# A change to a kernel

A Trainium2 kernel in raw Bass. Each change is traced through the code before it is run; then its result is given, and at the end why.

## The inputs

From the reference program:

~~~python
D_MODEL = 1024
BATCH = 1
SEQ = 512
DEPTH = 2
GRID_W = 64
CTX_LEN = 256
HEAD_DIM = 64
N_Q_HEADS = 8
N_KV_HEADS = 2
GQA_GROUP = N_Q_HEADS // N_KV_HEADS
ATTN_WIDTH = N_Q_HEADS * HEAD_DIM
KV_WIDTH = N_KV_HEADS * HEAD_DIM
CONV_GROUPS = 4
CONV_WIDTH = CONV_GROUPS * 64
CONV_K = 3
FOURIER_GROUPS = 4
FOURIER_GROUP_DIM = 64
FOURIER_WIDTH = FOURIER_GROUPS * FOURIER_GROUP_DIM
N_BRANCHES = 3
D_FF = 4 * D_MODEL
Q_BLOCK = 128
ROPE_THETA = 10000.0
ROPE_HALF = HEAD_DIM // 2
EPS = 1e-6
N_MOD = 6
OFF_B = 0
OFF_C = OFF_B + CONV_WIDTH
OFF_X = OFF_C + CONV_WIDTH
OFF_F = OFF_X + CONV_WIDTH
OFF_Q = OFF_F + FOURIER_WIDTH
OFF_K = OFF_Q + ATTN_WIDTH
OFF_V = OFF_K + KV_WIDTH
OFF_G = OFF_V + KV_WIDTH
IN_WIDTH = OFF_G + N_BRANCHES * D_MODEL
N_EVEN = (DEPTH + 1) // 2
N_ODD = DEPTH // 2
CONF_WIDTH = D_MODEL // 2
CONF_KERNEL = 31
LRU_WIDTH = D_MODEL // 2
LRU_HEADS = 8
LRU_HEAD_DIM = LRU_WIDTH // LRU_HEADS
LRU_CONV = 4
LRU_C = 8.0
AB_OUT = CONF_WIDTH + LRU_WIDTH
def setup_inputs(seed=0):
    out = dict(first_inputs(seed))
    for name, value in second_inputs(seed + 1).items():
        if name != "x":
            out[name + "_2"] = value
    return out
def setup_inputs(seed=0):
    import zlib
    import numpy as np
    out = dict(_drawn_inputs(seed))
    spreads = {}
    factors = {'ctx': 2.874,
     'g_q': 8.0,
     'g_k': 8.0,
     'conf_ln_b_2': 3.896,
     'lru_b_a_2': 22.341,
     'lru_b_x_2': 8.0}
    for name, (base, spread) in spreads.items():
        noise = np.random.default_rng([zlib.crc32(name.encode()), seed]).standard_normal(out[name].shape)
        drawn = base * np.exp(spread * noise) if base else spread * noise
        out[name] = __import__('jax').numpy.asarray(drawn.astype(out[name].dtype))
    for name, factor in factors.items():
        out[name] = (out[name] * factor).astype(out[name].dtype)
    return out
~~~

## The kernel

This version passes the check below. Parts that the changes do not touch are left out, as marked.

~~~python
import itertools
from contextlib import ExitStack
import numpy as np
import concourse.bass as bass
from concourse import mybir
F32 = mybir.dt.float32
F32R = mybir.dt.float32r
ALU = mybir.AluOpType
ACT = mybir.ActivationFunctionType
AX_X = mybir.AxisListType.X
P = 128
D = 1024
KB = D // P
SEQ = 512
CTX = 256
DEPTH = 2
HEAD = 64
N_HEADS = 8
N_MOD = 6
# ... lines 20 to 22 left out
R = 4
TILE = KB * P
# ... lines 25 to 82 left out
VCOL, N_VCOL = vector_columns()
def plan():
    steps, at = [], 0
    def add(kind, n, layer=0, stream="main"):
# ... lines 87 to 122 left out
def stream_tiles(w):
    out = []
    def cols(m, first, n):
        part = m[:, first:first + n * P].reshape(KB, P, n, P)
# ... lines 127 to 135 left out
    def mix(length):
        half, kts = length // 2, length // 2 // P
# ... lines 138 to 143 left out
        for i in range(0, rows.shape[1], TILE):
            t = np.zeros((P, TILE), np.float32)
            part = rows[:, i:i + TILE]
            t[:, :part.shape[1]] = part
            out.append(t)
    def fill(layer, stream):
        w_in, of = w["w_in"][layer], HALF_GROUPS[layer, stream][0]
        for kind, i in fill_tiles(layer, stream):
            if kind == "gate":
                cols(w_in, 14 * P + i % 2 * D + M_ORDER[i // 2] * P, 1)
            elif kind == "mod":
                part = w["w_mod"][of][i % 2 * 512:(i % 2 + 1) * 512, i // 2 * 256:(i // 2 + 1) * 256]
# ... lines 156 to 167 left out
    def ffn(gate, up, down):
        for first, n in FFN_GROUPS:
# ... lines 170 to 172 left out
            for m in range(KB):
                t = np.zeros((P, TILE), np.float32)
                part = down[first * P:(first + n) * P, m * P:(m + 1) * P]
                t[:, :n * P] = part.reshape(n, P, P).transpose(1, 0, 2).reshape(P, n * P)
                out.append(t)
    for kind, layer, stream, at in plan()[0]:
# ... lines 179 to 296 left out
        if self.i is not None and id(sem) in self.per:
# ... lines 298 to 300 left out
    def next(self, sem, n=1):
        self.n[id(sem)] = self.n.get(id(sem), 0) + n
        return self.now(sem)
# ... lines 304 to 312 left out
def build(nc, ws, vecs, mats, ropes, x_in, ctx_in, bv_in, out, upto=None):
# ... lines 314 to 317 left out
    with ExitStack() as stack:
# ... lines 319 to 327 left out
        h_hi = sb("h_hi", [P, KB, SEQ], F32R)
        h_lo = sb("h_lo", [P, KB, SEQ], F32R)
# ... lines 330 to 333 left out
        scr = sb("scr", [P, 4, SEQ])
        vec = sb("vec", [P, N_VCOL])
        mat = sb("mat", [P, 4 * P])
        mod = sb("mod", [P, DEPTH, N_MOD * KB, 2])
        gain = sb("gain", [P, DEPTH, 2, 2, KB])
# ... lines 339 to 345 left out
        eps = sb("eps", [P, 1])
# ... lines 347 to 356 left out
        banks = stack.enter_context(nc.psum_tensor("bank4", [P, 4, SEQ], F32))
        bank = [banks[:, i, :] for i in range(4)]
        ring = stack.enter_context(nc.psum_tensor("ring", [P, R, SEQ], F32))
        ones, ident, head_ones, causal = (mat[:, i * P:(i + 1) * P] for i in range(4))
# ... lines 361 to 414 left out
        lo_ready = sem("lo_ready")
# ... lines 416 to 481 left out
        s_half_sq = sem("half_squares_ready")
# ... lines 483 to 503 left out
        s_rstd = sem("rstd_ready")
# ... lines 505 to 513 left out
        s_x_sum = sem("x_squares_summed")
        s_x_root = sem("x_roots_ready")
        s_mod_cols = sem("mod_columns_ready")
        s_mod_in = [sem(f"mod_weights_loaded{i}") for i in range(MOD_BUFFERS)]
        s_mod_read = sem("mod_weights_used")
        s_chunk_sum = sem("mod_products_summed")
        s_strip_sum = sem("mod_products_summed_on_strips")
# ... lines 521 to 535 stand in the diff
            return x if stream == "main" else xc
        def first_row(i):
            return ring[:, 2 * i, 0:2 * P]
        def first_rows(i):
            return scr[:, 3 - i, CTX:]
# ... lines 541 to 557 left out
        def summed(kind, layer, stream):
            return kind in ("roots", "norm2", "post_mix", "post_ffn") or (kind, layer) == ("pre_mix", 0)
# ... lines 560 to 566 left out
        def ctx_shift(k):
            return mod[:, 1, k:k + 1, 1:2].rearrange("p a b -> p (a b)")
# ... lines 569 to 571 left out
        root_cols, rstd_cols = small[:, 48:52], small[:, 52:56]
# ... lines 573 to 636 left out
            t = fl.tiles.index(("mod", 2 * half))
# ... lines 638 to 660 left out
        def square_at(k, first, last=None):
# ... lines 662 to 683 left out
        def grouped(eng, n, first, body, C, per=None, size=R):
            turns = n // size
            turn[0] = None
            if first + turns * size + LEAD > n_tiles:
                turns -= 1
            if turns > 1:
                with eng.Fori(0, turns, 1) as i:
                    C.enter(i, per or {})
                    turn[0] = i
                    for u in range(size):
                        body(first + u, u, i * size)
                    C.leave(turns)
                turn[0] = None
            else:
                turns = 0
            for u in range(turns * size, n):
                body(first + u, u, 0)
# ... lines 701 to 773 left out
        def _(act):
# ... lines 775 to 790 left out
            def squares(src, n, T, residual=False):
                for k in range(n):
# ... lines 793 to 796 left out
                    nc.scalar.activation(scr[:, k % 2, :T], src(k), ACT.Square).then_inc(sq_ready, 1)
# ... lines 798 to 801 left out
            def upper(n, src, dst, bias=None, then=None, first=hi_ready):
                for k in range(n):
# ... lines 804 to 807 left out
                    if bias is None:
                        nc.scalar.activation(dst(k), src(k), ACT.Copy).then_inc(made, 1)
                    else:
                        nc.scalar.activation(dst(k), src(k), ACT.Identity, bias=bias(k)).then_inc(made, 1)
            def column_roots(T, cols=root_cols):
                n = T // P
                nc.scalar.activation(cols[:, 0:n].rearrange("p (a b) -> p a b", b=1), banks[:, 0:n, 0:1], ACT.Sqrt,
                                     bias=eps[:, 0:1], scale=1.0 / D).then_inc(root_ready, 1)
# ... lines 816 to 832 left out
            def biased(c, off, o, func, column):
                nc.scalar.activation(o, ring[:, c % R, :], func, bias=column).then_inc(evac, 1)
# ... lines 835 to 837 left out
            def ab(first):
                def tile(n, o, func, bias, scale=1.0):
# ... lines 840 to 842 left out
                    nc.scalar.activation(o, ring[:, c % R, :], func, bias=bias, scale=scale).then_inc(post, 1)
# ... lines 844 to 850 left out
                def lru_gates(c):
                    split(c)
                    for b in range(4):
# ... lines 854 to 858 left out
                        nc.scalar.activation(z[:, 8 + b, :], bank[i][:, :], ACT.Tanh, bias=half_ba[:, b:b + 1],
                                             scale=0.5).then_inc(s_gread, 1)
                        nc.scalar.activation(scr[:, b, :], bank[i + 1][:, :], ACT.Tanh, bias=half_bx[:, b:b + 1],
                                             scale=0.5).then_inc(s_gread, 1)
# ... lines 863 to 881 left out
                def drive_roots():
                    for b in range(4):
                        act.wait_ge(s_one_less, b + 1)
                        nc.scalar.activation(scr[:, b, :], scr[:, b, :], ACT.Sqrt, scale=-0.25).then_inc(s_drive, 1)
# ... lines 886 to 930 left out
                for b in range(4):
                    act.wait_ge(s_ln, b + 1)
                    nc.scalar.activation(y_hi[:, b, :], z[:, 4 + b, :], ACT.Silu, bias=v("ln_b", b)).then_inc(act_own, 1)
                    C.next(act_own)
                    nc.scalar.activation(z[:, 4 + b, :], z[:, 4 + b, :], ACT.Silu, bias=v("ln_b", b)).then_inc(s_conf_hi, 1)
# ... lines 936 to 990 left out
            def query_key_parts(h, first=0, last=4):
# ... lines 992 to 996 left out
                for o, src, scale in parts[first:last]:
                    nc.scalar.activation(o, src, ACT.Copy, scale=scale).then_inc(s_qk_hi, 1)
            def exponentials(h, n):
# ... lines 1000 to 1002 left out
                nc.scalar.activation(e[:, j:j + P], e[:, j:j + P], ACT.Exp, bias=a_col).then_inc(s_exp, 1)
# ... lines 1004 to 1006 left out
            def row_sent(h):
                if h == 7:
                    act.wait_ge(s_gated, 1)
                act.dma_start(row_of(h), row[0][h:h + 1, :].unsqueeze(1).to_broadcast([1, P, SEQ])).then_inc(s_row_at[h % 2], 16)
# ... lines 1011 to 1014 left out
            def ml_in(first):
# ... lines 1016 to 1023 left out
                def biased(u):
# ... lines 1025 to 1030 left out
                    nc.scalar.activation(o, o, ACT.Identity, bias=column).then_inc(s_v_first if u == 9 else act_own, 1)
# ... lines 1032 to 1040 left out
                nc.scalar.activation(rows[1], rows[1], ACT.Ln, bias=mat[f_rows, 0:1]).then_inc(s_act, 1)
# ... lines 1042 to 1070 left out
            def step(ins):
                ins.then_inc(act_own, 1)
                act.wait_ge(act_own, C.next(act_own))
            def mlstm(first):
# ... lines 1075 to 1095 left out
                def fill(h, n):
# ... lines 1097 to 1104 left out
                    if t % 2 or h == 7:
                        nc.scalar.activation(z[:, 8 + h, :], fill_bank(h, 1), ACT.Tanh, bias=o_bias[:, h:h + 1],
                                             scale=0.5).then_inc(s_gate_read, 1)
# ... lines 1108 to 1112 left out
                for h in range(N_HEADS):
# ... lines 1114 to 1126 left out
                    else:
                        root_table()
                        roots(0, N_HEADS - 2)
                        nc.scalar.activation(unused_exp[:, :], eps[:, 0:1], ACT.Exp)
# ... lines 1131 to 1146 left out
                for h in range(N_HEADS):
                    act.wait_ge(s_normed, h + 1)
                    nc.scalar.activation(y_hi[:, h, :], head_out(h), ACT.Copy).then_inc(hi_ready, 1)
                    if h == 0:
                        numerator_square(N_HEADS - 1)
# ... lines 1152 to 1177 stand in the diff
                    act.wait_ge(s_first_shift, 1)
                if part == 0 and stream == "main":
                    act.dma_start(z[:, 14:16, :], ropes.rearrange("p (a t) -> p a t", a=2)).then_inc(s_rope, 16)
                if part:
                    act.wait_ge(ss_ready, C.next(ss_ready))
                    column_roots(T)
                upper(KB, lambda k: scr[:, k % 4, :T], lambda k: h_hi[:, k, :T],
                      lambda k: mod[:, layer, part * KB + k, s:s + 1],
                      (lambda: split(first - LEAD + 2)) if (layer, stream, part) == (0, "ctx", 0) else None, s_first_hi)
            def first_mod(first):
# ... lines 1188 to 1194 left out
                column_roots(CTX, first_roots("ctx"))
                split(first - LEAD)
                split(first - LEAD + 1)
            def x_roots():
                act.wait_ge(s_x_sum, 1)
                nc.scalar.activation(first_roots("main"), bank[3][:, 0:4], ACT.Sqrt, bias=eps[:, 0:1], scale=1.0 / D)\
                    .then_inc(s_x_root, 1)
            def v_tile(stream, c):
                T = length(stream)
# ... lines 1204 to 1206 left out
            def v_upper(stream):
                T = length(stream)
# ... lines 1209 to 1213 left out
            def head_tile(layer, stream, c, n, ss0):
# ... lines 1215 to 1221 left out
                nc.scalar.activation(z[:, b, :T], ring[:, c % R, :T], ACT.Copy, scale=g).then_inc(evac, 1)
            def head_roots(n, T, ss0, rot0=None):
                act.wait_ge(ss_ready, ss0 + n + 1)
                w = 2 * (T // P)
                nc.scalar.activation(head_root(n, w), bank[0][:, 8 * n:8 * n + w], ACT.Sqrt, bias=eps[:, 0:1],
                                     scale=1.0 / HEAD).then_inc(root_ready, 1)
# ... lines 1228 to 1282 left out
            def attention(layer, stream, first):
# ... lines 1284 to 1287 left out
                def fill(i):
                    for t, k in fl.share(i):
# ... lines 1290 to 1294 left out
                        if kind == "gate":
# ... lines 1296 to 1300 left out
                            nc.scalar.activation(gate_out(n)[:, :T], fl.bank(fl.job[t])[:, :], ACT.Tanh,
                                                 scale=0.5)\
# ... lines 1303 to 1318 left out
                def exponentials(n):
                    act.wait_ge(s_max, max0 + n + 1)
                    if main:
                        h, qt = divmod(n, 4)
                        nc.scalar.activation(probs(stream, n), two_flat(ring, 0, 2)[:, 0:nk], ACT.Exp,
                                             bias=mx[:, h % 2, qt:qt + 1], accum_out=p_sums[:, qt, h:h + 1])\
# ... lines 1325 to 1365 left out
            def merge(layer, stream, first):
                T = length(stream)
                def gate(m):
# ... lines 1369 to 1371 left out
                    nc.scalar.activation(attn_gate(m)[:, :T], ring[:, c % R, :T], ACT.Tanh, scale=0.5).then_inc(evac, 1)
# ... lines 1373 to 1380 left out
                for j in range(4):
                    split(first + KB + j)
                    for m in (2 * j, 2 * j + 1):
                        act.wait_ge(t_ready, C.next(t_ready))
                        nc.scalar.activation(h_hi[:, m, :T], z[:, m, :T], ACT.Copy, scale=0.5).then_inc(hi_ready, 1)
            def ff(layer, stream, first):
                T = length(stream)
                def body(c, u, off):
# ... lines 1389 to 1409 left out
            def kv_norm1(first):
# ... lines 1411 to 1416 left out
                nc.scalar.activation(z[:, CTX_K, :CTX], ring[:, first % R, :CTX], ACT.Copy, scale=v("gk1")).then_inc(evac, 1)
# ... lines 1418 to 1433 left out
            nc.scalar.activation(small[:, 4:8], small[:, 0:4], ACT.Exp, scale=-1.0).then_inc(s_lam, 1)
# ... lines 1435 to 1474 left out
        def _(pe):
            C = Counts()
            def three(o, a_hi, a_lo, b_hi, b_lo, start, stop):
                nc.tensor.matmul(o, a_hi, b_hi, start=start, stop=False)
                nc.tensor.matmul(o, a_hi, b_lo, start=False, stop=False)
                return nc.tensor.matmul(o, a_lo, b_hi, start=False, stop=stop)
# ... lines 1481 to 1483 left out
            def w(c, k, n=P):
                return w_hi[:, c % R, k * n:(k + 1) * n], w_lo[:, c % R, k * n:(k + 1) * n]
# ... lines 1486 to 1493 left out
            def first_block(c, n, T, lo_at):
                pe.wait_ge(s_first_hi, C.now(s_first_hi))
                for u in range(n):
                    w_hi0, w_lo0 = w(c + u, 0)
# ... lines 1498 to 1502 left out
            def abreast(c, n, T, k0, off=0):
# ... lines 1504 to 1506 left out
                for k in range(1, KB):
                    pe.wait_ge(lo_ready, k0 + k + 1)
# ... lines 1509 to 1531 left out
            def x_spread():
                pe.wait_ge(s_x_rstd, 1)
                for tt in range(SEQ // P):
                    m = nc.tensor.transpose(bank[3][:, tt * P:(tt + 1) * P], first_main[:, tt:tt + 1].to_broadcast([P, P]),
                                            ident)
                m.then_inc(s_x_spread, 1)
# ... lines 1538 to 1543 left out
            def spread_rstd(T, spread):
                pe.wait_ge(s_rstd, C.next(s_rstd))
# ... lines 1546 to 1549 left out
            def blocks_ready(k0):
                return lambda k: pe.wait_ge(lo_ready, k0 + k + 1)
# ... lines 1552 to 1579 left out
            def x_sums():
                pe.wait_ge(s_x_added, KB)
                for tt in range(4):
                    m = nc.tensor.matmul(bank[3][:, tt:tt + 1], x_total[:, tt // 2, tt % 2 * P:(tt % 2 + 1) * P],
                                         ones[:, 0:1], start=True, stop=True)
                m.then_inc(s_x_sum, 1)
# ... lines 1586 to 1608 left out
            def kv_norm1(first):
                k0 = C.now(lo_ready)
# ... lines 1611 to 1631 left out
            def front(layer, stream, first):
                T, nf = length(stream), mix_tiles(stream)
                k0, qn0 = C.now(lo_ready), C.now(s_qn) + (1 if layer else 0)
# ... lines 1635 to 1658 left out
                half, nkt = T // 2, T // 2 // P
# ... lines 1660 to 1698 left out
            def attention(layer, stream, first):
# ... lines 1700 to 1768 left out
                def turn_probs(n):
# ... lines 1770 to 1772 left out
                    src, o = probs(stream, n), turned(stream, n)
# ... lines 1774 to 1823 left out
            def reciprocals_spread(b, T):
# ... lines 1825 to 1829 left out
                for qt in range(T // P):
                    m = nc.tensor.transpose(bank[b][:, qt * P:(qt + 1) * P],
                                            scr[:, qt, b * P:(b + 1) * P], ident)
                m.then_inc(s_spread, 1)
            def merge(stream, first):
                T = length(stream)
                for m in range(KB):
                    ready(first + m)
                    product(first + m, T, h_hi, h_lo)
# ... lines 1839 to 1842 left out
                for j in range(4):
                    c = first + KB + j
                    ready(c)
                    for i, o in enumerate((ring[:, c % R, :T], bank[j][:, :T])):
                        for k in range(4):
                            m = three(o, *w(c, 4 * i + k), y_hi[:, 4 + k, :T], y_lo[:, 4 + k, :T], k == 0, k == 3)
                        m.then_inc(tile_done if i else s_part, 1)
            def w_o(T, first):
                k0 = C.now(lo_ready)
                C.next(lo_ready, KB)
# ... lines 1853 to 1888 stand in the diff
                for j in range(2):
# ... lines 1890 to 1922 stand in the diff
                        return
                    ready(c, off)
                    if u % 16 < KB:
                        product(c, T, h_hi, h_lo)
# ... lines 1927 to 1931 left out
                if (layer, stream) == (0, "main"):
                    for u in range(64):
                        body(first + u, u, 0)
                        for i in summed_after(u - 1):
                            if i < LATE_SUMS:
                                strips_turned(i)
                        for i in summed_after(u):
                            if i < LATE_SUMS:
# ... lines 1940 to 1951 stand in the diff
                    for q in range(4):
                        m = nc.tensor.matmul(strip_sums(i, s)[32 * q:32 * q + 32, :], ones[:, 0:32],
                                             mod_products(i, s)[:, 2 * P * q:2 * P * (q + 1)], start=True, stop=True)
                m.then_inc(s_strip_sum, 1)
            def strips_turned(i):
                pe.wait_ge(s_strip_rows, i + 1)
                for s in range(2 if i < 2 else 1):
                    for j in range(2):
                        m = nc.tensor.matmul(turned_sums(i)[:, :, j, s], strip_rows(i, s)[:, j * P:(j + 1) * P],
                                             ident[:, 0:P:32], start=True, stop=True)
# ... lines 1962 to 1969 left out
            def plain(n, first, a_hi, a_lo, split_first=KB):
                k0 = C.now(lo_ready)
                C.next(lo_ready, split_first)
                def body(c, u, off):
                    ready(c, off)
                    product(c, SEQ, a_hi, a_lo, before=blocks_ready(k0) if u == 0 and split_first else None)
                grouped(pe, n, first, body, C)
            def ab(first):
                k0 = C.now(lo_ready)
                C.next(lo_ready, KB)
                def tile(n):
                    ready(first + n)
                    product(first + n, SEQ, h_hi, h_lo)
                C.next(s_first_hi)
                abreast(first, 3, SEQ, k0)
# ... lines 1985 to 2070 left out
            def four_abreast(first):
                k0 = C.now(lo_ready)
# ... lines 2073 to 2084 left out
                for k in range(1, KB - 2):
                    pe.wait_ge(lo_ready, k0 + k + 1)
                    for u in range(4):
                        block(u, k)
                pe.wait_ge(lo_ready, k0 + KB)
# ... lines 2090 to 2092 left out
            def deferred_spread():
                pe.wait_ge(s_rstd, C.next(s_rstd))
# ... lines 2095 to 2133 left out
            def mlstm(first):
# ... lines 2135 to 2205 left out
                for h in range(N_HEADS):
                    more = h + 1 < N_HEADS
                    for n in range(4):
# ... lines 2209 to 2234 left out
                        if n == 1 and not more:
                            pe.wait_ge(s_rstd, C.next(s_rstd))
# ... lines 2237 to 2248 left out
                for k in range(KB):
                    if k + 2 == N_HEADS - 2:
                        pe.wait_ge(s_rstd, C.next(s_rstd))
# ... lines 2252 to 2257 left out
                    for u in range(2) if k else (1, 0):
                        if k == 0:
                            pe.wait_ge(s_gated if u == 0 else s_gate_read, N_HEADS if u == 0 else gate0 + 15)
                        m = three(ring[:, (c + u) % R, :], *w(c + u, k), y_hi[:, k, :], y_lo[:, k, :], k == 0, k == KB - 1)
                        if k == KB - 1:
                            m.then_inc(tile_done, 1)
            pe.sem_inc(tile_done, FIRST + R)
            for kind, layer, stream, first in steps:
# ... lines 2266 to 2272 stand in the diff
                    part_sums(length(stream), 3, 1, False, True).then_inc(s_ctx_sum, 1)
                    C.next(root_ready)
# ... lines 2275 to 2281 stand in the diff
                    mixed_norm(layer, first)
                elif kind == "front":
                    front(layer, stream, first)
                elif kind == "kv_norm1":
                    kv_norm1(first)
# ... lines 2287 to 2290 left out
                elif kind == "w_o":
                    w_o(length(stream), first)
# ... lines 2293 to 2307 left out
        def _(dve):
            C = Counts()
            def step(ins, sem=dve_own):
                ins.then_inc(sem, 1)
                dve.wait_ge(sem, C.next(sem))
# ... lines 2313 to 2320 left out
            def f(ap):
                return ap.bitcast(F32)
            def lower_w(c, off=0):
                t = c + LEAD
                if isinstance(off, int) and t >= n_tiles:
                    return
                if isinstance(off, int) and t in raw_tiles:
# ... lines 2328 to 2332 left out
                nc.vector.tensor_tensor(w_lo[:, u, :], raw[:, u, :], f(w_hi[:, u, :]), ALU.subtract).then_inc(w_ready, 1)
            def lower(n, src, dst, hi, bias=None, before=None):
                if before:
                    before(0)
                for k in range(n):
                    if before and k + 1 < n:
                        before(k + 1)
                    dve.wait_ge(hi_ready, C.next(hi_ready))
                    step(nc.vector.scalar_tensor_tensor(dst(k), src(k), bias(k) if bias else 0.0, f(hi(k)),
                                                   ALU.add, ALU.subtract), lo_ready)
# ... lines 2343 to 2363 stand in the diff
                    for k in range(KB + 1):
# ... lines 2365 to 2390 stand in the diff
                             None if part or (layer, stream) != (0, "ctx") else first_shift)
            def column_rstd(T, kept=None, between=None):
                if kept is None:
                    dve.wait_ge(root_ready, C.next(root_ready))
                elif kept is first_main:
# ... lines 2396 to 2399 left out
                roots = root_cols if kept is None else kept
                nc.vector.reciprocal(rstd_cols[:, :T // P], roots[:, :T // P]).then_inc(s_rstd, 1)
                C.next(s_rstd)
# ... lines 2403 to 2414 left out
            def normed_parts(T, src, gain_of, shift_of=None, kept=None, shift_made=None):
# ... lines 2416 to 2419 left out
                for k in range(KB + lag):
# ... lines 2421 to 2430 left out
                    if k >= lag:
# ... lines 2432 to 2434 left out
                        nc.vector.scalar_tensor_tensor(h_lo[:, n, :T], scr[:, n % 4, :T], shift_of(n) if shift_of else 0.0,
                                                       f(h_hi[:, n, :T]), ALU.add, ALU.subtract).then_inc(lo_ready, 1)
# ... lines 2437 to 2444 left out
            def last_squares(src, T):
                nc.vector.tensor_tensor(scr[:, 3, :T], src, src, ALU.mult).then_inc(s_acc, 1)
            def squares_done():
                dve.sem_inc(s_acc, 1)
# ... lines 2449 to 2459 left out
            def first_added(i):
                dve.wait_ge(s_first_cols, 2 - i)
                bias = vec[:, VCOL["b_mod0"][0] + i * KB:VCOL["b_mod0"][0] + (i + 1) * KB]
# ... lines 2463 to 2492 left out
            def head_rstds(n, T):
                w = 2 * (T // P)
                dve.wait_ge(root_ready, C.next(root_ready))
                nc.vector.reciprocal(head_rstd(n, w), head_root(n, w)).then_inc(s_head_rstd, 1)
# ... lines 2497 to 2529 left out
                T, nf, main = length(stream), mix_tiles(stream), stream == "main"
# ... lines 2531 to 2594 left out
            def queries(stream, n):
                h, j = divmod(n, 2) if stream == "main" else (n, n % 2)
                src = slice(j * CTX, (j + 1) * CTX) if stream == "main" else slice(0, CTX)
# ... lines 2598 to 2602 left out
                nc.vector.scalar_tensor_tensor(y_lo[0:HEAD, 7, o], z[s, Z_Q + b, src], HEAD ** -0.5, f(y_hi[s, 7, o]),
                                               ALU.mult, ALU.subtract).then_inc(s_q, 1)
                C.next(s_q, 2)
            def attention(layer, stream, first):
# ... lines 2607 to 2648 left out
                def lower_probs(n):
# ... lines 2650 to 2652 left out
                    nc.vector.tensor_tensor(lo[:, :, q], turned(stream, n), f(hi[:, :, q]), ALU.subtract).then_inc(s_p, 1)
# ... lines 2654 to 2696 left out
            def merge(stream, first):
# ... lines 2698 to 2710 left out
                def low(m):
                    dve.wait_ge(hi_ready, C.next(hi_ready))
                    issue(nc.vector.scalar_tensor_tensor(h_lo[:, m, :T], z[:, m, :T], 0.5, f(h_hi[:, m, :T]), ALU.mult,
                                                         ALU.subtract), lo_ready)
# ... lines 2715 to 2731 left out
            def residual(c, m, off, m_off, layer, stream, part):
                T, xs, s = length(stream), x_of(stream), int(stream == "ctx")
                done(c, off)
                g = part * KB + m
                g = mod[:, layer, g, s:s + 1] if isinstance(m_off, int) else \
                    mod[:, layer, bass.ds(m_off + g, 1), s:s + 1].rearrange("p o n -> p (o n)")
                o = at(xs[:, :, :T], m, m_off)
                step(nc.vector.scalar_tensor_tensor(o, ring[:, c % R, :T], g, o, ALU.mult, ALU.add), post)
                return o
            def w_o(layer, stream, first):
                T = length(stream)
                for u in range(KB):
# ... lines 2744 to 2754 stand in the diff
                o, bias = mod[:, 1, i * KB:(i + 1) * KB, 0:n], vec[:, b0:b0 + KB]
                if late:
                    step(nc.vector.tensor_tensor(o, mod_sums(i, late)[:, :, 0:n], bias.rearrange("p (j o) -> p j o", o=1)
                                                 .to_broadcast([P, KB, n]), ALU.add))
                else:
                    step(nc.vector.tensor_tensor(o.rearrange("p (q j) s -> p q j s", j=2), turned_sums(i)[:, :, :, 0:n],
                                                 bias.rearrange("p (q j o) -> p q j o", j=2, o=1)
                                                 .to_broadcast([P, 4, 2, n]), ALU.add))
                if i in (1, 4):
                    gains(1, i // 3, n)
            def ff(layer, stream, first):
                T = length(stream)
                def mod_step(u):
# ... lines 2768 to 2783 left out
                    if u == 50:
                        dve.wait_ge(root_ready, C.now(root_ready))
                        nc.vector.reciprocal(rstd_cols[:, :CTX // P], first_roots("ctx")[:, :CTX // P]).then_inc(s_rstd, 1)
                        C.next(s_rstd)
# ... lines 2788 to 2804 left out
                def body(c, u, off, between=None):
# ... lines 2806 to 2851 left out
            def passed(n, first):
                def body(c, u, off):
# ... lines 2854 to 2857 left out
            def ab(first):
# ... lines 2859 to 3017 left out
                nc.vector.reciprocal(rstd_cols, root_cols).then_inc(s_ln_rstd, 1)
# ... lines 3019 to 3029 left out
            def residual_parts(i, first, mixed, gain):
# ... lines 3031 to 3036 left out
                for k in range(KB + 1):
# ... lines 3038 to 3040 left out
                    if k:
                        made = hi_ready if k > 1 else s_first_hi
                        dve.wait_ge(made, C.next(made))
                        nc.vector.scalar_tensor_tensor(h_lo[:, k - 1, :], x[:, k - 1, :], v(gain, k - 1),
                                                       f(h_hi[:, k - 1, :]), ALU.mult, ALU.subtract).then_inc(lo_ready, 1)
# ... lines 3046 to 3059 left out
            def ffn(layer, first):
# ... lines 3061 to 3064 left out
                nc.vector.reciprocal(rstd_cols[:, :], root_cols[:, :]).then_inc(s_rstd, 1)
# ... lines 3066 to 3120 left out
            def ml_in(first):
# ... lines 3122 to 3125 left out
                nc.vector.reciprocal(rstd_cols[:, :], root_cols[:, :]).then_inc(s_rstd, 1)
# ... lines 3127 to 3318 left out
            for kind, layer, stream, first in steps:
# ... lines 3320 to 3331 left out
                elif kind == "norm2":
                    if stream == "ctx":
                        dve.wait_ge(s_x_root, 1)
                        nc.vector.reciprocal(first_main, first_main).then_inc(s_x_rstd, 1)
# ... lines 3336 to 3380 left out
~~~

## The check

Each version is built for the chip and then run in the instruction-level simulator with its race detector on. The run must end, and the outputs must be finite and agree with the reference within bounds. A version can fail by a data race, a semaphore race, a deadlock, NaN or inf, wrong values, a read of memory that it has not written, or a refusal by the build. The simulator fills memory that was never written with NaN and refuses most reads of bytes that still belong to an earlier tile. The race detector takes semaphore waits and drains, with what follows from them, as order. Queue order serves between TensorE's matmuls and transposes, except in the row-tile case below; on another engine it does not order a compute instruction's write after an earlier compute instruction's read, whatever the distance. It also counts as data races, when nothing orders them, two engines on one PSUM bank and 32-partition quadrant, reads included; two matmuls from different row tiles of one tiling mode into one bank and quadrant; and two Pool instructions in which different Q7 cores both read or both write the same 16 partitions, the cores being counted from each operand's start partition. A wait on an engine's compute instruction covers its earlier compute instructions. Most reads of SBUF or PSUM bytes last written under another tensor's name are refused, padding included.

## Change 1, to the kernel above

~~~diff
--- before.py
+++ after.py
@@ -521,15 +521,18 @@
         s_strip_rows = sem("mod_strip_rows_copied")
         s_out = sem("stored")
         block = stack.enter_context(nc.Block())
-        HALF = SEQ // 2
-        def half(j):
-            return slice(j * HALF, (j + 1) * HALF)
-        def half_out(c, j):
-            return bank[3][:, 0:HALF] if j else ring[:, c % R, 0:HALF]
-        def half_sum(j):
-            return bank[2][:, HALF:HALF + 2] if j else bank[0][:, 0:2]
-        def half_rstd(j):
-            return bank[2 * j][:, 0:HALF]
+        def half(j, T):
+            return slice(j * T // 2, (j + 1) * T // 2)
+        def half_out(c, j, T):
+            return bank[3][:, 0:T // 2] if j else ring[:, c % R, 0:T // 2]
+        def half_sum(j, T):
+            n, o = T // 2 // P, j * SEQ // 2
+            return bank[2 * j][:, o:o + n]
+        def half_cols(j, T):
+            n = T // 2 // P
+            return slice(j * n, (j + 1) * n)
+        def half_rstd(j, T):
+            return bank[2 * j][:, 0:T // 2]
         def length(stream):
             return SEQ if stream == "main" else CTX
         def x_of(stream):
@@ -1152,26 +1155,27 @@
                         C.next(s_pv, 4 * N_HEADS)
                     if h == 1:
                         roots(N_HEADS - 2, N_HEADS)
-            def half_roots(j):
+            def half_roots(j, T):
                 act.wait_ge(ss_ready, C.next(ss_ready))
-                nc.scalar.activation(root_cols[:, 2 * j:2 * j + 2], half_sum(j), ACT.Sqrt, bias=eps[:, 0:1], scale=1.0 / D)\
+                nc.scalar.activation(root_cols[:, half_cols(j, T)], half_sum(j, T), ACT.Sqrt, bias=eps[:, 0:1], scale=1.0 / D)\
                     .then_inc(root_ready, 1)
-            def halved_norm(layer, part):
-                half_roots(0)
+            def halved_norm(layer, stream, part):
+                T, s = length(stream), int(stream == "ctx")
+                half_roots(0, T)
                 for j in range(2):
                     for k in range(KB):
                         if j == 0 and k == 3:
-                            half_roots(1)
+                            half_roots(1, T)
                         act.wait_ge(t_ready, C.next(t_ready))
-                        nc.scalar.activation(h_hi[:, k, half(j)], scr[:, k % 4, half(j)], ACT.Identity,
-                                             bias=mod[:, layer, part * KB + k, 0:1])\
+                        nc.scalar.activation(h_hi[:, k, half(j, T)], scr[:, k % 4, half(j, T)], ACT.Identity,
+                                             bias=mod[:, layer, part * KB + k, s:s + 1])\
                             .then_inc(hi_ready if j + k else s_first_hi, 1)
             def norm(layer, stream, first, part):
                 T, src, s = length(stream), x_of(stream), int(stream == "ctx")
                 if part:
                     root_table()
-                if part and stream == "main":
-                    halved_norm(layer, part)
+                if part:
+                    halved_norm(layer, stream, part)
                     return
                 begun(first)
                 if (layer, stream, part) == (0, "ctx", 0):
@@ -1853,36 +1857,35 @@
                 def body(c, u, off):
                     ready(c, off)
                     product(c, T, h_hi, h_lo, before=blocks_ready(k0) if u == 0 else None)
-                if T < SEQ:
-                    grouped(pe, KB, first, body, C)
-                    return
                 for u in range(KB - 1):
                     body(first + u, u, 0)
                 c = first + KB - 1
                 ready(c)
                 for j in range(2):
+                    if j and T < SEQ:
+                        x_sums()
                     for k in range(KB):
                         if j and k == 4:
-                            half_sums(0)
+                            half_sums(0, T)
                         if j and k == 7:
-                            half_spread(0)
-                        m = three(half_out(c, j), *w(c, k), h_hi[:, k, half(j)], h_lo[:, k, half(j)], k == 0, k == KB - 1)
+                            half_spread(0, T)
+                        m = three(half_out(c, j, T), *w(c, k), h_hi[:, k, half(j, T)], h_lo[:, k, half(j, T)], k == 0, k == KB - 1)
                     m.then_inc(tile_done if j else s_half, 1)
-            def half_sums(j):
+            def half_sums(j, T):
                 pe.wait_ge(s_half_sq, C.next(s_half_sq))
-                for n in range(2):
+                for n in range(T // 2 // P):
                     for part in range(2):
-                        m = nc.tensor.matmul(half_sum(j)[:, n:n + 1], scr[:, 2 + part, (2 * j + n) * P:(2 * j + n + 1) * P],
+                        m = nc.tensor.matmul(half_sum(j, T)[:, n:n + 1], scr[:, 2 + part, j * T // 2 + n * P:j * T // 2 + (n + 1) * P],
                                              ones[:, 0:1], start=not part, stop=bool(part))
                 m.then_inc(ss_ready, 1)
                 C.next(root_ready)
-            def half_spread(j):
+            def half_spread(j, T):
                 pe.wait_ge(s_rstd, C.next(s_rstd))
-                for n in range(2):
-                    m = nc.tensor.transpose(half_rstd(j)[:, n * P:(n + 1) * P],
-                                            rstd_cols[:, 2 * j + n:2 * j + n + 1].to_broadcast([P, P]), ident)
+                for n in range(T // 2 // P):
+                    m = nc.tensor.transpose(half_rstd(j, T)[:, n * P:(n + 1) * P],
+                                            rstd_cols[:, half_cols(j, T)][:, n:n + 1].to_broadcast([P, P]), ident)
                 m.then_inc(s_rspread, 1)
-            def abreast_halves(c, n, k0):
+            def abreast_halves(c, n, T, k0):
                 for u in range(n):
                     ready(c + u)
                 pe.wait_ge(s_first_hi, C.now(s_first_hi))
@@ -1890,33 +1893,35 @@
                     for k in range(KB):
                         if j + k == 0:
                             for u in range(n):
-                                o, (w_hi0, w_lo0) = ring[:, (c + u) % R, half(0)], w(c + u, 0)
-                                nc.tensor.matmul(o, w_hi0, h_hi[:, 0, half(0)], start=True, stop=False)
-                                nc.tensor.matmul(o, w_lo0, h_hi[:, 0, half(0)], start=False, stop=False)
+                                o, (w_hi0, w_lo0) = ring[:, (c + u) % R, half(0, T)], w(c + u, 0)
+                                nc.tensor.matmul(o, w_hi0, h_hi[:, 0, half(0, T)], start=True, stop=False)
+                                nc.tensor.matmul(o, w_lo0, h_hi[:, 0, half(0, T)], start=False, stop=False)
                             pe.wait_ge(lo_ready, k0 + 1)
                             for u in range(n):
-                                nc.tensor.matmul(ring[:, (c + u) % R, half(0)], w(c + u, 0)[0], h_lo[:, 0, half(0)],
+                                nc.tensor.matmul(ring[:, (c + u) % R, half(0, T)], w(c + u, 0)[0], h_lo[:, 0, half(0, T)],
                                                  start=False, stop=False)
                             continue
                         pe.wait_ge(lo_ready, k0 + KB * j + k + 1)
                         for u in range(n):
-                            m = three(ring[:, (c + u) % R, half(j)], *w(c + u, k), h_hi[:, k, half(j)], h_lo[:, k, half(j)],
+                            m = three(ring[:, (c + u) % R, half(j, T)], *w(c + u, k), h_hi[:, k, half(j, T)], h_lo[:, k, half(j, T)],
                                       k == 0, k == KB - 1)
                             if j and k == KB - 1:
                                 m.then_inc(tile_done, 1)
                         if j == 0 and k == 1:
-                            half_sums(1)
+                            half_sums(1, T)
                         if j == 0 and k == 3:
-                            half_spread(1)
+                            half_spread(1, T)
+                if T < SEQ:
+                    x_spread()
             def ff(layer, stream, first):
                 T = length(stream)
                 k0 = C.now(lo_ready)
-                C.next(lo_ready, 2 * KB if stream == "main" else KB)
+                C.next(lo_ready, 2 * KB)
                 C.next(s_first_hi)
                 wide = 3 if stream == "main" else 2
                 def body(c, u, off):
-                    if stream == "main" and c == first and isinstance(off, int):
-                        abreast_halves(c, wide, k0)
+                    if c == first and isinstance(off, int):
+                        abreast_halves(c, wide, T, k0)
                     elif u % 16 == 0:
                         abreast(c, wide, T, k0, off)
                     if u % 16 < wide:
@@ -1940,12 +1945,10 @@
                                 strips_summed(i)
                         if u == 52:
                             spread_rstd(CTX, bank[0])
-                elif stream == "main":
+                else:
                     for u in range(16):
                         body(first + u, u, 0)
                     grouped(pe, 48, first + 16, body, C, size=16)
-                else:
-                    grouped(pe, 64, first, body, C, size=16)
             def strips_summed(i):
                 pe.wait_ge(s_mod_read, mod_last(i, KB - 1) + 1)
                 for s in range(2 if i < 2 else 1):
@@ -2266,7 +2269,7 @@
                 if kind == "mod":
                     first_mod()
                 elif kind == "x_roots":
-                    x_sums()
+                    continue
                 elif kind == "roots":
                     pe.wait_ge(root_ready, C.now(root_ready))
                     part_sums(length(stream), 2, FF_SQUARES, True, False)
@@ -2275,7 +2278,7 @@
                 elif kind == "post_ffn":
                     last_norm(first, ring[:, 0, :] if layer else bank[0])
                 elif kind in ("norm2", "pre_mix"):
-                    if kind == "norm2" and stream == "main":
+                    if kind == "norm2":
                         continue
                     column_norm(first, length(stream), 1 if kind == "norm2" else FF_SQUARES, bank[0], stream == "ctx")
                 elif kind == "post_mix":
@@ -2343,21 +2346,23 @@
             def both(src, hi, lo):
                 step(nc.vector.tensor_copy(hi, src))
                 step(nc.vector.tensor_tensor(lo, src, f(hi), ALU.subtract), lo_ready)
-            def last_half(layer, c, j):
+            def last_half(layer, stream, c, j):
+                T, s = length(stream), int(stream == "ctx")
                 if j:
                     done(c)
                 else:
                     dve.wait_ge(s_half, C.next(s_half))
-                o = x[:, KB - 1, half(j)]
-                step(nc.vector.scalar_tensor_tensor(o, half_out(c, j), mod[:, layer, 3 * KB - 1, 0:1], o, ALU.mult, ALU.add),
+                o = x_of(stream)[:, KB - 1, half(j, T)]
+                step(nc.vector.scalar_tensor_tensor(o, half_out(c, j, T), mod[:, layer, 3 * KB - 1, s:s + 1], o, ALU.mult, ALU.add),
                      post if j else dve_own)
-                nc.vector.tensor_tensor(scr[:, 3, half(j)], o, o, ALU.mult).then_inc(s_half_sq, 1)
-            def half_reciprocals(j):
+                nc.vector.tensor_tensor(scr[:, 3, half(j, T)], o, o, ALU.mult).then_inc(s_half_sq, 1)
+            def half_reciprocals(j, T):
                 dve.wait_ge(root_ready, C.next(root_ready))
-                nc.vector.reciprocal(rstd_cols[:, 2 * j:2 * j + 2], root_cols[:, 2 * j:2 * j + 2]).then_inc(s_rstd, 1)
+                nc.vector.reciprocal(rstd_cols[:, half_cols(j, T)], root_cols[:, half_cols(j, T)]).then_inc(s_rstd, 1)
                 C.next(s_rstd)
-            def halved_norm(layer, part, c):
-                half_reciprocals(0)
+            def halved_norm(layer, stream, part, c):
+                T, src, s = length(stream), x_of(stream), int(stream == "ctx")
+                half_reciprocals(0, T)
                 l0 = C.now(lo_ready)
                 for j in range(2):
                     dve.wait_ge(s_rspread, C.next(s_rspread))
@@ -2365,26 +2370,26 @@
                         if k < KB:
                             if k >= 4:
                                 dve.wait_ge(lo_ready, l0 + KB * j + k - 3)
-                            nc.vector.scalar_tensor_tensor(scr[:, k % 4, half(j)], x[:, k, half(j)],
-                                                           gain[:, layer, part // 3, 0, k:k + 1], half_rstd(j),
+                            nc.vector.scalar_tensor_tensor(scr[:, k % 4, half(j, T)], src[:, k, half(j, T)],
+                                                           gain[:, layer, part // 3, s, k:k + 1], half_rstd(j, T),
                                                            ALU.mult, ALU.mult).then_inc(t_ready, 1)
                             C.next(t_ready)
                         if k:
                             made = hi_ready if j + k > 1 else s_first_hi
                             dve.wait_ge(made, C.next(made))
-                            nc.vector.scalar_tensor_tensor(h_lo[:, k - 1, half(j)], scr[:, (k - 1) % 4, half(j)],
-                                                           mod[:, layer, part * KB + k - 1, 0:1],
-                                                           f(h_hi[:, k - 1, half(j)]), ALU.add, ALU.subtract)\
+                            nc.vector.scalar_tensor_tensor(h_lo[:, k - 1, half(j, T)], scr[:, (k - 1) % 4, half(j, T)],
+                                                           mod[:, layer, part * KB + k - 1, s:s + 1],
+                                                           f(h_hi[:, k - 1, half(j, T)]), ALU.add, ALU.subtract)\
                                 .then_inc(lo_ready, 1)
                             C.next(lo_ready)
                         if j == 0 and k == 1:
-                            last_half(layer, c, 1)
+                            last_half(layer, stream, c, 1)
                         if j == 0 and k == 3:
-                            half_reciprocals(1)
+                            half_reciprocals(1, T)
             def norm(layer, stream, part, first=0):
                 T, src, s = length(stream), x_of(stream), int(stream == "ctx")
-                if part and stream == "main":
-                    halved_norm(layer, part, first - 1)
+                if part:
+                    halved_norm(layer, stream, part, first - 1)
                     return
                 normed_parts(T, src, lambda k: gain[:, layer, part // 3, s, k:k + 1],
                              lambda k: mod[:, layer, part * KB + k, s:s + 1], None if part else first_main if (layer, stream) == (0, "main") else first_roots(stream),
@@ -2744,11 +2749,8 @@
                     lower_w(first + u)
                     if u < KB - 1:
                         add_squares(residual(first + u, u, 0, 0, layer, stream, 2), T, start=u == 0)
-                    elif stream == "main":
-                        last_half(layer, first + u, 0)
                     else:
-                        squares_done()
-                        last_squares(residual(first + u, u, 0, 0, layer, stream, 2), T)
+                        last_half(layer, stream, first + u, 0)
             def mod_added(i, late=0):
                 dve.wait_ge(s_chunk_sum, i + 1)
                 b0, n = VCOL["b_mod1"][0] + i * KB, 2 if i < 2 else 1
~~~

### Trace

1. Hunks in order.
 - Helpers: `half`, `half_out`, `half_sum`, `half_rstd` take T, and `half_cols` is new. They touch `bank[0]`, `bank[2]`, `bank[3]` and the ring.
 - ACT: `half_roots` and `halved_norm` take T and stream, and `norm` with `part` always goes halved (`root_cols`, `h_hi`, `s_first_hi`, `hi_ready`).
 - PE `w_o`: the ctx `grouped` path goes, ctx now splits its last tile, and `x_sums()` is called between the halves when `T < SEQ` (`bank[3]`, `s_x_added`, `s_x_sum`).
 - PE `half_sums`, `half_spread`, `abreast_halves` take T, and `x_spread()` follows the last for ctx (`bank[3]`, `s_x_spread`).
 - PE `ff`: 2*KB of `lo_ready` for both streams; ctx unrolls 16 tiles, then a group of 48.
 - PE dispatch: `x_roots` and ctx `norm2` become `continue`.
 - DVE: `last_half`, `half_reciprocals`, `halved_norm`, `norm` take stream.
 - DVE `w_o`: ctx drops `squares_done` and `last_squares` for `last_half`.

2. Slices for main, T = 512. `half(1)` is 256:512, `half_sum(1)` is `bank[2][:, 256:258]`, `half_cols(1)` is 2:4, `half_rstd(1)` is `bank[2][:, 0:256]`. All equal the old constants, so main keeps its behaviour.

3. Slices for ctx, T = 256, one 128-column chunk per half. `half(1)` is 128:256. `half_sum(0)` is `bank[0][:, 0:1]` and `half_sum(1)` is `bank[2][:, 256:257]`. `half_cols` gives 0:1 and 1:2. `half_rstd` is 128 columns of `bank[0]` or `bank[2]`. The chunk in `half_sums`, `j * T // 2 + n * P`, evaluates left to right as (j*256)//2 + 0 = 128 for j = 1, so it takes 128:256 of `scr[:, 2 + part]`. The index arithmetic agrees on all three engines.

4. Do the half counts balance for ctx? PE `half_sums` gives one `ss_ready` per half and ACT `half_roots` consumes one per half. ACT gives one `root_ready` per half and DVE `half_reciprocals` consumes one. DVE gives one `s_rstd` per half, and PE `half_spread` waits for it and gives one `s_rspread`. `lo_ready` is 8 + 8 = 16 on DVE, and PE advances by `2 * KB` = 16. `s_first_hi` rises once, at j + k = 0, and is read once. The counts match.

5. The new `x_sums()` in `w_o`. For ctx the last tile runs as follows. At j = 0, eight `three` calls write `ring[:, c % R, 0:128]` and `s_half` rises. At j = 1, `if j and T < SEQ: x_sums()` runs. It waits `s_x_added >= KB`, then issues four matmuls into `bank[3][:, tt:tt + 1]`, tt = 0..3, with the last one raising `s_x_sum`. Columns 0..3 of bank 3 now hold the main stream's square sums.

6. Who reads those columns? ACT `x_roots`: `act.wait_ge(s_x_sum, 1)`, then `activation(first_roots("main"), bank[3][:, 0:4], ACT.Sqrt, ...)`, which raises `s_x_root`. That read cannot start before `s_x_sum` rises, that is, before the last matmul of `x_sums` is done.

7. What does PE issue next? Still at j = 1, k = 0: `three(half_out(c, 1, T), ...)`. `half_out` for j = 1 is `bank[3][:, 0:T // 2]`, which is `bank[3][:, 0:128]`. It contains columns 0..3, on all 128 partitions, and the first matmul has `start=True`. So the queue is four sum matmuls to columns 0..3, then at once 24 matmuls over columns 0..127 of the same bank.

8. Does a wait stand between the ACT read and that write? `ready(c)` was called before `for j`, ahead of `x_sums`, so it cannot cover a read that starts afterwards. `three` prints in full as three matmuls with no wait. The only PE waits left in the j = 1 loop are `half_sums(0, T)` at k == 4, on `s_half_sq`, and `half_spread(0, T)` at k == 7, on `s_rstd`. Both come after the k = 0..3 writes. `s_x_root` is awaited by DVE in its norm2 branch, not by PE in `w_o`. Nothing orders the Sqrt read before the `start=True` matmul.

9. Could PE and ACT still be separated by placing? Both touch bank 3 and all four quadrants. The Trainium skill's page on PSUM says that TensorE writing and ScalarE reading one bank and quadrant at once is a collision, and that colliding reads mostly return wrong data. Disjoint columns would not help, and here the columns are the same. If the matmul wins, the square sums are gone, and the rstd of the main stream is taken from a projection output.

10. How did the old code avoid this? On ctx it called `x_sums()` at its own `x_roots` step, and the last tile went through `grouped` into the ring, so `bank[3]` had no half output. The main stream used `bank[3]` for a half but called no `x_sums` there. The change is the first to put both uses in bank 3 back to back.

11. Could a deadlock come first? The j = 0 half raises `s_half` before `x_sums` waits, so DVE's `last_half(..., 0)` can run. DVE's norm2 for ctx waits `s_x_root`, which needs ACT `x_roots`, which needs only `s_x_sum`. ACT reaches `x_roots` ahead of norm2: the earlier version already had ACT's norm2 depending on DVE work placed behind `s_x_root`. The lines that raise `s_x_added` are left out; nothing printed closes a cycle.

12. `x_spread` after `abreast_halves`: four transposes fill `bank[3][:, 0:512]`, while DVE `last_half(..., 1)` reads `half_out` there. That read comes in DVE at j = 0, k = 1, on a `step` that waits for completion, before the `lo_ready` increments for later k. PE waits for all 16 before `x_spread`, so that reuse is ordered. `s_x_rstd` is raised before DVE's norm, so its wait is satisfied.

13. The ctx `ff` loop: 16 unrolled bodies plus 48 grouped by 16 gives 64 tiles, as before. `isinstance(off, int)` holds at u = 0, so `abreast_halves` runs once. In `w_o` the DVE no longer runs `squares_done`/`last_squares`, and PE no longer runs the `column_norm` that went with them; the rest of the `s_acc` count is in left-out lines.

14. Weighing. The slice arithmetic and half counts hold. The fault is in bank 3: `x_sums` writes columns 0..3, ACT reads them after `s_x_sum`, and PE overwrites columns 0..127 in its next instructions with no wait on `s_x_root`. It exists on every schedule, because the order is missing whichever side runs first, and the race detector should name it before any output is compared. Wrong values would be only its consequence. The forecast is a data race on PSUM bank 3 between the matmul of the last ctx `w_o` tile's second half and the Sqrt in `x_roots`.

Verdict before the run: it fails with a data race (chance of passing: 4 in 100).

### Result

The version failed with a data race.

~~~text
PsumBankConflict: PSUM bank conflict (core 0): Activation READ(bank4) and the earlier PE WRITE(bank4) both use PSUM bank 3, partitions 0-31, and nothing orders them: the earlier instruction is PE instruction #1801 and engine Activation is only synchronized with PE instructions through #1799.
Prior Instruction I-6402 :  PE Matmult out=[dt.float32@bank4_set+1536:[[2048, 128], [1, 128]]] in=[dt.float32r@h_lo_set+128:[[4096, 128], [1, 128]], dt.float32r@w_hi_set+3072:[[4096, 128], [1, 128]]] start_tensor_calc=False stop_tensor_calc=False tile_size=(128, 128) tile_position=(0, 0) 
Current Instruction I-1157 : ACT Activation wait:S[x_squares_summed]>=1 out=[dt.float32@small_set+56:[[64, 128], [1, 4]]] in=[dt.float32@bank4_set+1536:[[2048, 128], [1, 4]], dt.float32@eps_set:[[1, 128], [1, 1]], 0.0009765625, 0] func=ActivationFunctionType.Sqrt  update:S[x_roots_ready]++1
~~~

## Trying a fix

Steps 7 and 8 found it. PE #1801 is the `h_lo` matmul of `three` at j = 1, k = 0, writing `bank[3]`; Activation's Sqrt on `x_squares_summed` is ordered only through #1799. A repair can make PE wait for `s_x_root` after `x_sums()`, keeping the new placement.

~~~diff
--- before.py
+++ after.py
@@ -1865,4 +1865,5 @@
                     if j and T < SEQ:
                         x_sums()
+                        pe.wait_ge(s_x_root, 1)
                     for k in range(KB):
                         if j and k == 4:
~~~

`s_x_root` rises when the Sqrt has completed, so every later matmul into `bank[3]` follows that read. The new risk is a deadlock, but the message shows Activation reaching the Sqrt with no dependence on PE past #1799, and the Sqrt itself needs only `s_x_sum`. `s_x_root` rises once and no count changes. What remains is a second fault behind the first, in the ctx halves or in left-out lines; a pass is likelier. Chance of passing: 77 in 100.

The patched version passed the check.

The pass confirms the missing order: with the one added wait the conflict is gone, and no deadlock or other fault follows in the simulator; the patched version was not run on a chip. The patch cures the fault and keeps the change. It gives up the overlap of ACT's Sqrt with PE's second half, which bank 3 cannot allow. `x_spread()`, which writes the bank later, already waits for `s_x_rstd`.

## Why change 1 failed

A semaphore that releases a reader does not hold back its producer: before PE writes the same PSUM bank and quadrant again, that write must be ordered after the read, by a wait on the reader or through another engine that has waited for it. Before the change, the ctx tiles of `w_o` went to the ring, and `x_spread` waits for `s_x_rstd`, which DVE raises only after `s_x_root`. A chip could be harmed too: beyond the collision, the `start=True` matmul can replace the sums before they are read.

The trace in hindsight. The forecast was right, and steps 5 to 8 decided it. Step 1 is wrong that `half_reciprocals` and `norm` on DVE now take stream: `half_reciprocals` takes T, and `norm` took stream before the change. Step 4's "is read once" is wrong: PE and DVE each wait for `s_first_hi`, and PE waits for it again in `first_block`. Step 13 leaves the `s_acc` count to left-out lines, and step 11 the raising of `s_x_added`; step 11 also argues the place of ACT's `x_roots` from the earlier version, since ACT's step dispatch is not printed. The patched version, which differs only in the added wait, settles these for the simulator.

To carry over. When a PE routine whose PSUM result another engine reads is moved between matmuls, check which bank and quadrants the next matmuls write and whether PE waits for that reader first, directly or through another engine.
